# A change to a kernel

A Trainium2 kernel in raw Bass. Each change is traced through the code before it is run; then its result is given, and at the end why.

## The inputs

From the reference program:

~~~python
D_MODEL = 1024
BATCH = 1
SEQ = 256
DEPTH = 1
DEC_BATCH = 8
DEC_SEQ = 1
PAST_LEN = 1024
PAGE_SIZE = 128
HEAD_DIM = 64
A_HEADS = 8
A_WIDTH = A_HEADS * HEAD_DIM
A_DECAY_RANK = 64
A_ICLR_RANK = 64
A_GATE_RANK = 128
A_GN_EPS = 64e-5
B_HEADS = 8
B_KV_HEADS = 2
B_GROUP = B_HEADS // B_KV_HEADS
B_WIDTH = B_HEADS * HEAD_DIM
KV_WIDTH = B_KV_HEADS * HEAD_DIM
CMP_BLOCK = 32
CMP_HIDDEN = 128
SEL_BLOCK = 64
SEL_RATIO = SEL_BLOCK // CMP_BLOCK
TOP_N = 16
WINDOW = 512
Q_BLOCK = 128
FORCE_SCORE = 1e4
N_BUCKETS = 32
MAX_EXACT = N_BUCKETS // 2
MAX_DISTANCE = 1024
N_EXPERTS = 32
TOP_K = 4
D_FF = 1024
SWIGLU_ALPHA = 1.702
SWIGLU_LIMIT = 7.0
MOE_CHUNK = 128
NORM_EPS = 1e-6
NEG_INF = -1e30
A_COLS = (A_WIDTH, A_WIDTH, A_WIDTH, A_DECAY_RANK, A_ICLR_RANK, A_GATE_RANK)
A_PROJ = 3 * A_WIDTH + A_DECAY_RANK + A_ICLR_RANK + A_GATE_RANK
B_PROJ = B_WIDTH + 6 * KV_WIDTH + 3 * B_HEADS
GATE_PROJ = 2 * D_MODEL
MIX_COLS = (A_PROJ, B_PROJ, GATE_PROJ)
~~~

The reference program's inputs, by name, type and shape:

~~~text
x_prompt: float32 [1, 256, 1024]
x_sample: float32 [8, 1, 1024]
cache_cmp_kv: float32 [1, 80, 128, 2, 2, 64]
cache_sel_kv: float32 [1, 80, 128, 2, 2, 64]
state_win_kv: float32 [1, 8, 512, 2, 2, 64]
state_rwkv: float32 [1, 8, 8, 64, 64]
state_rwkv_shift: float32 [1, 8, 1792]
page_table: int32 [8, 8]
norm_attn: float32 [1, 1024]
w_in: float32 [1, 1024, 5144]
mu_shift: float32 [1, 1792]
w0: float32 [1, 512]
w_decay_up: float32 [1, 64, 512]
a0: float32 [1, 512]
w_iclr_up: float32 [1, 64, 512]
w_gate_up: float32 [1, 128, 512]
k_k: float32 [1, 512]
k_a: float32 [1, 512]
r_k: float32 [1, 8, 64]
ln_x_w: float32 [1, 512]
ln_x_b: float32 [1, 512]
pe_cmp_k: float32 [1, 32, 64]
pe_cmp_v: float32 [1, 32, 64]
w_cmp_k1: float32 [1, 2048, 128]
w_cmp_k2: float32 [1, 128, 64]
w_cmp_v1: float32 [1, 2048, 128]
w_cmp_v2: float32 [1, 128, 64]
rel_bias: float32 [32, 8]
w_br_a: float32 [1, 512, 1024]
w_br_b: float32 [1, 512, 1024]
w_out: float32 [1, 1024, 1024]
norm_ffn: float32 [1, 1024]
w_router: float32 [1, 1024, 32]
b_router: float32 [1, 32]
w_up: float32 [1, 32, 1024, 2048]
b_up: float32 [1, 32, 2048]
w_down: float32 [1, 32, 1024, 1024]
b_down: float32 [1, 32, 1024]
norm_final: float32 [1024]
~~~

## The kernel

This version passes the check below. Parts that the changes do not touch are left out, as marked.

~~~python
import math
from contextlib import ExitStack
import numpy as np
import concourse.bass as bass
from concourse import mybir
F32 = mybir.dt.float32
BF16 = mybir.dt.bfloat16
I32 = mybir.dt.int32
U32 = mybir.dt.uint32
ALU = mybir.AluOpType
ACT = mybir.ActivationFunctionType
AX = mybir.AxisListType.X
P = 128
D = 1024
KD = D // P
TP, TS = 256, 8
T = TP + TS
TILES = [(0, P), (P, P), (TP, TS)]
HD = 64
AP_COLS = 1792
NA_T = AP_COLS // P
QT, KVT, GT, MT = 14, 18, 24, 25
NT = 41
CH = 64
NORM_EPS, GN_EPS = 1e-6, 64e-5
NPAGE, PAGE, NB = 8, 128, 8
PAST = NPAGE * PAGE
NEG = -1e30
SCALE = HD ** -0.5
NEXP, TOPK, FF = 32, 4, 1024
# ... lines 31 to 33 left out
SLOTS = 64
MORE = 16
NCHUNK = NEXP + MORE
PRM = {}
# ... lines 38 to 40 left out
    PRM[_n] = _r
    _r += _c
NPRM = _r
def shape_constants():
# ... lines 45 to 73 left out
    rank = np.stack([i[:, None] < i[None, :], np.ones((P, P), bool)], 1).astype(f)
    tok = (P * np.arange(3)[None, :, None] + i[:, None, None]) + np.zeros((1, 1, TOPK), int)
    dest = np.stack([2 * tok + 1, 2 * (TOPK * tok + np.arange(TOPK)) + 1], -1).astype(f)
    pick = (np.arange(NEXP)[:, None] == np.arange(NEXP + 1)[None, :]).astype(f)
    return masks, carry, hot, cmp_seen, cols, samples, numbers, rank, dest, pick
def build(nc, a, o, scratch):
    ctx = ExitStack()
    with ctx:
        stage_sems = []
        def sem(name, lasting=False):
            s = nc.alloc_semaphore(name)
            if not lasting:
                stage_sems.append(s)
            return s
        def clear_semaphores():
# ... lines 89 to 96 stand in the diff
        def stepper(eng, chain):
            def step(ins, signal=None):
                s = signal or chain
                s.n += 1
                ins.then_inc(s.sem, 1)
                eng.wait_ge(s.sem, s.n)
            return step
        act_chain, dve_chain, pool_chain = (Signal(n + "_step", lasting=True) for n in ("act", "dve", "pool"))
        psum = ctx.enter_context(nc.psum_tensor("bank", [P, 8, 512], F32))
        banks = [psum[:, i, :] for i in range(8)]
        masks = sb(ctx, "masks", [P, 3 * P + 11 * CH])
        ident, mean_m, ones_m = (masks[:, P * j:P * j + P] for j in range(3))
        id_m, low_m, up_m, upi_m, level0T_m, *level_m = (masks[:, 3 * P + CH * j:3 * P + CH * j + CH] for j in range(11))
        prm = sb(ctx, "prm", [P, NPRM])
        gain = sb(ctx, "ffn_gain", [P, D])
        R = {}
        after = P
# ... lines 114 to 118 left out
        R["in"] = sem("route_consts_in", True)
        x = sb(ctx, "x", [P, 3, D])
        top_w = sb(ctx, "top_w", [P, 3, TOPK])
        src_row = sb(ctx, "src_row", [P, NCHUNK], U32)
        slot_tw = sb(ctx, "slot_tokens", [P, NCHUNK, 2])
        over = sb(ctx, "overflow", [1, 2 * MORE], I32)
# ... lines 125 to 130 stand in the diff
        outs = Signal("outputs_written", lasting=True)
        win_copied = sem("window_copied", lasting=True)
        yaT = sb(front, "yaT", [P, 4, T])
        C = {}
        def cmp_piece(pool, p):
            src = a["cache_cmp_kv"][0].rearrange("n (q s r) a g d -> (n q s) (r a g d)", q=4, s=8)
            for t in range(2):
                pool.indirect_dma_start(C["raw"][p][:, t, :], None, src,
                                        bass.IndirectOffsetOnAxis(ap=C["idx"][:, p, t:t + 1], axis=0)).then_inc(C["raw_in"][p], 16)
# ... lines 140 to 147 left out
        def rwkv():
# ... lines 149 to 152 left out
            C["hT"] = sb(front, "hT", [P, KD, T])
# ... lines 154 to 163 left out
            with ExitStack() as st:
# ... lines 165 to 171 left out
                br = sb(st, "bt_tok_rb", [P, 16, 2, HD])
# ... lines 173 to 176 left out
        def project(ps, ar, q, wc, av, br, vt, ktt, r, k, v):
            with nc.Block() as block, ExitStack() as st:
                hT = C["hT"]
                w = sb(st, "w_group", [P, 3, KD, 256])
                rows = sb(st, "prm_rows", [NPRM, P])
                ss = sb(st, "square_sums", [P, 3])
# ... lines 183 to 202 left out
                sq, ms, root, xn_ok = sem("squares"), sem("mean_squares"), sem("roots"), sem("xn_ready")
                prmT, pv, hTp, hT_ok = sem("prm_turned"), sem("prev_turned"), sem("h_turned"), sem("h_ready")
                proj, evict = sem("proj_done"), sem("proj_evicted")
                ps_ok, lin, lora, lev = Signal("lora_shift_done"), sem("lora_in_ready"), sem("lora_done"), sem("lora_evicted")
                sq_ok, kkn = sem("kk_squares_ready"), sem("kk_sum_done")
                pre, exps, pv_read = Signal("cum_ready"), sem("exps_done"), Signal("prev_read")
                kvp, kv_ok, shp, sh_ok = sem("kv_turned"), sem("kv_ready"), sem("shift_turned"), sem("shift_ready")
                sh_out = sem("shift_stored")
                smr, smp, sm_ok, sm_st = Signal("sample_ready"), sem("sample_turned"), sem("sample_rows_ready"), sem("sample_stored")
                tin, tokp, tk_a, tk_d = Signal("tok_inputs_ready"), sem("tok_turned"), sem("tok_ready_act"), sem("tok_ready_dve")
# ... lines 213 to 217 left out
                def _(sp):
                    sp.dma_start(x[:, 0, :], a["x_prompt"][0, 0:P, :]).then_inc(x_in, 16)
                    sp.dma_start(x[:, 1, :], a["x_prompt"][0, P:TP, :]).then_inc(x_in, 16)
                    sp.dma_start(x[0:TS, 2, :], a["x_sample"][:, 0, :]).then_inc(x_in, 16)
# ... lines 222 to 233 left out
                    for b, name in enumerate(("cmp", "sel", "win")):
                        for t in range(2):
                            sp.dma_start(o[name + "_p"][0, 0, P * t:P * t + P].rearrange("t a g d -> t (a g d)"),
                                         kvtok[:, t, 256 * b:256 * b + 256]).then_inc(outs.sem, 16)
                        dst = o["win_s"][0, :, 511] if name == "win" else o[name + "_s"][0, :, 0]
                        sp.dma_start(dst.rearrange("t a g d -> t (a g d)"),
                                     kvtok[0:TS, 2, 256 * b:256 * b + 256]).then_inc(outs.sem, 16)
                    outs.n += 16 * 9
                    sp.wait_ge(sm_ok, 6)
                    sp.dma_start(scratch["rwkv_in"].rearrange("c b n -> b c n"), small_rows).then_inc(sm_st, 16)
                    sp.wait_ge(sm_st, 16)
                @block.gpsimd
                def _(pool):
                    pool.dma_start(shift_rows, a["state_rwkv_shift"][0]).then_inc(sh_in, 16)
                    for name, n in (("norm_attn", 8), ("mu_shift", 14), ("w0", 4), ("a0", 4), ("k_k", 4), ("k_a", 4), ("r_k", 4)):
                        src = a[name][0].flatten() if len(a[name].shape) > 2 else a[name][0]
                        pool.dma_start(rows[PRM[name]:PRM[name] + n, :], src.rearrange("(r c) -> r c", c=P)).then_inc(prm_in, 16)
                    pool.dma_start(carry, a["c_carry"]).then_inc(ca_in, 16)
                    pool.wait_ge(sh_ok, 4)
                    pool.dma_start(o["shift_p"][0], shift_out[0:1, :]).then_inc(sh_out, 16)
                    pool.dma_start(o["shift_s"][0], shift_out[1:9, :]).then_inc(sh_out, 16)
                    pool.wait_ge(sh_out, 32)
# ... lines 256 to 322 left out
                def _(dve):
                    step = stepper(dve, dve_chain)
                    tt_, ts_, stt = nc.vector.tensor_tensor, nc.vector.tensor_scalar, nc.vector.scalar_tensor_tensor
# ... lines 326 to 408 left out
                def _(pe):
# ... lines 410 to 441 left out
                    def lora_up(i):
                        cs = slice(P * (i % 4), P * (i % 4) + P)
# ... lines 444 to 468 left out
                    for i in range(6):
                        t0, n = TILES[i // 2]
# ... lines 471 to 501 left out
        def rwkv_chunks(ar, q, bk, wc, av, br, vt, ktt, r, v):
            with nc.Block() as block, ExitStack() as st:
                L, X, Y, AK, RK = (sb(st, "m_" + n, [P, 16, HD]) for n in ("L", "X", "Y", "AK", "RK"))
# ... lines 505 to 527 left out
                def _(sp):
                    heads = lambda t: t.rearrange("b (h d) -> (b h) d", h=8)
                    rows = lambda t, i: t.rearrange("b h i j -> (b h) (i j)")[:, half * HD * i:half * HD * (i + 1)]
                    for i in range(2):
                        ps_ = slice(n * i, n * i + n)
                        sp.dma_start(sS[ps_].rearrange("p i j -> p (i j)"), rows(a["state_rwkv"][0], i)).then_inc(s_in, 16)
                        for c, src in enumerate((0, 1, 2, 3, 5)):
                            sp.dma_start(vec[ps_, c, :], heads(scratch["rwkv_in"][src])).then_inc(s_in, 16)
                        sp.dma_start(val[ps_, :], heads(scratch["rwkv_in"][4])[:, half * i:half * i + half]).then_inc(s_in, 16)
                    cmp_weights(sp, C["w1"], 0, C["w_in"])
                    for i, n_ in enumerate("kv"):
                        sp.dma_start(C["w2"][:, i], a[f"w_cmp_{n_}2"][0]).then_inc(C["w_in"], 16)
                    sp.wait_ge(soe, 1)
                    for g, gs in enumerate(halves_of):
                        sp.dma_start(o["wkv_p"][0, 0].rearrange("(m g) i j -> g i m j", g=2)[g], out_st[gs]).then_inc(wkv_out, 16)
                @block.scalar
                def _(act):
                    copy = lambda dst, src: nc.scalar.activation(dst, src, ACT.Copy)
                    for i in range(N):
                        act.wait_ge(t1d, i + 1)
                        if i >= 2:
                            act.wait_ge(dxd, i - 1)
                        copy(T1[:, 8 * (i % 2):8 * (i % 2) + 8], blocks(i % 2)).then_inc(t1e, 1)
                        if i in (1, 2):
                            tt = i - 1
                            act.wait_ge(akd, tt + 1)
                            copy(av[:, 8 * tt:8 * tt + 8, 1, :], blocks(6 + tt)).then_inc(ake, 1)
                    act.wait_ge(wud, 1)
                    copy(wu[:, 0:8].rearrange("p b c d -> p (b c d)"), psum[:, 0:2, :].rearrange("p a b -> p (a b)")).then_inc(wu_a, 1)
                    for i in range(2):
                        act.wait_ge(nd, i + 1)
                        copy(NS[:, 8 * i:8 * i + 8], blocks(6 + i)).then_inc(ne, 1)
                    act.wait_ge(so, 1)
                    copy(out_st[:], banks[0][:, 0:256].rearrange("p (m t) -> p m t", m=4)).then_inc(soe, 1)
                    act.wait_ge(yd, 1)
                    copy(y[:, :, P:TP].rearrange("p m (c t) -> p c m t", c=2), banks[5].rearrange("p (c m t) -> p c m t", c=2, m=4))
                @block.gpsimd
                def _(pool):
                    step = stepper(pool, pool_chain)
                    tt_ = nc.gpsimd.tensor_tensor
                    pool.wait_ge(C["idx_ok"], 8)
                    cmp_piece(pool, 0)
                    for tt in range(2):
                        bs = slice(8 * tt, 8 * tt + 8)
                        wide = lambda mk: mk[:, None, :].to_broadcast([P, 8, HD])
                        pool.wait_ge(l_ok.sem, tt + 1)
                        step(tt_(X[:, bs], L[:, bs], wide(level_m[0]), ALU.mult))
                        step(tt_(X[:, bs], X[:, bs], wide(id_m), ALU.add), x_ok)
                    for c in range(1, 4):
                        step(tt_(Dg[:, 4 * c:4 * c + 4], id_m[:, None, :].to_broadcast([P, 4, HD]),
                                 wc[:, :, c:c + 1].to_broadcast([P, 4, HD]), ALU.mult), dg_ok)
# ... lines 579 to 828 left out
                    b = scratch["bias"].tensor
# ... lines 830 to 847 left out
                def _(pool):
                    for p in range(1, 8):
                        cmp_piece(pool, p)
                    step = stepper(pool, pool_chain)
                    for m in range(4):
                        pool.wait_ge(aff, m + 1)
                        step(nc.gpsimd.tensor_tensor(y[:, m, :], y[:, m, :], bonus[:, m, :], ALU.add))
                        step(nc.gpsimd.tensor_tensor(yaT[:, m, :], y[:, m, :], C["gate"][:, m, :], ALU.mult))
# ... lines 856 to 1035 left out
        def attend_prompt(sel, rows, qg, yb, B0, B1, gtok, sc_, sel_in, bin_):
            with nc.Block() as block, ExitStack() as st:
# ... lines 1038 to 1056 left out
                def _(sp):
                    sp.dma_start(cseen[:], a["c_cmp_seen"]).then_inc(cin, 16)
                    for g in range(2, NG // 2):
                        sp.wait_ge(mtd, 2 * (g - 1))
                        gate_weights(sp, g)
                    sp.dma_start(sc_["const"][:], a["c_samples"]).then_inc(sc_["in"], 16)
                    sp.dma_start(sc_["bias"], bass.AP(scratch["bias"].tensor, ZERO, [[0, 16], [NX, 8], [1, PAST + 1]])).then_inc(sc_["in"], 16)
                    sp.wait_ge(cin, 16)
                @block.gpsimd
                def _(pool):
                    step = stepper(pool, pool_chain)
                    step(nc.gpsimd.memset(pc[:], 0.0), pc_ok)
                    src = a["cache_sel_kv"][0].rearrange("n (q r) a g d -> (n q) (r a g d)", r=4)
                    step = stepper(pool, pool_chain)
                    step(nc.gpsimd.memset(sc_["Q"], 0.0), sc_["q_ok"])
                    for g, gs in enumerate(halves_of):
                        for j in range(2):
                            for r in range(4):
                                h = 8 * j + 4 * g + r
                                step(nc.gpsimd.tensor_copy(sc_["Q"][gs, 4 * j:4 * j + 4, h], qg[gs, r, TP + 4 * j:TP + 4 * j + 4]), sc_["q_ok"])
                    for s in range(NB):
                        pool.wait_ge(mtd, s + 1)
                        for c in range(2):
                            pool.indirect_dma_start(sel[:, s, c].rearrange("p r n -> p (r n)"), None, src,
                                                    bass.IndirectOffsetOnAxis(ap=rows[:, 2 * s + c:2 * s + c + 1], axis=0)).then_inc(sel_in[s], 16)
                @block.scalar
                def _(act):
# ... lines 1084 to 1091 left out
                    for i, (h, tt) in enumerate(units):
                        nk = P * (tt + 1)
                        act.wait_ge(se_, i + 1)
                        for br in range(2):
                            ins = nc.scalar.activation(s_sb[:, i % 2, br, 0:nk], s_sb[:, i % 2, br, 0:nk], ACT.Exp,
                                                       bias=mx[:, i, br:br + 1], accum_out=den[:, i, br:br + 1])
# ... lines 1098 to 1106 left out
                def _(dve):
                    step = stepper(dve, dve_chain)
                    tt_, ts_, stt = nc.vector.tensor_tensor, nc.vector.tensor_scalar, nc.vector.scalar_tensor_tensor
# ... lines 1110 to 1133 left out
                    def scores(i):
                        h, tt = units[i]
                        nk = P * (tt + 1)
                        bias = (B0, B1)[tt][:, h, ::-1][:, None, :].to_broadcast([P, 2, nk])
# ... lines 1138 to 1168 left out
                def _(pe):
# ... lines 1170 to 1240 left out
                    for i in range(16):
                        lo, n = (0, KD) if i < 8 else (KD // 2 * (i % 2), KD // 2)
# ... lines 1243 to 1248 left out
        def attend_samples(sel, qg, yb, B1, sc_, sel_in, br_in):
            with nc.Block() as block, ExitStack() as st:
                Q, bias, const, c_in = (sc_[z] for z in ("Q", "bias", "const", "in"))
# ... lines 1252 to 1256 left out
                parts = spare[:, 1281:1281 + 16 * HD].rearrange("p (a d) -> p a d", d=HD)
# ... lines 1258 to 1261 left out
                ss, sw, PTc = b1[:, 0:PAST + 1], b1[:, PAST + 1:PAST + 514], b1[:, PAST + 514:PAST + 514 + P]
# ... lines 1263 to 1267 left out
                score, pick, mn = sb(st, "blk_score", [P, 17]), sb(st, "blk_pick", [P, 17]), sb(st, "blk_min", [P, 2])
# ... lines 1269 to 1274 left out
                misc, turned, ev_a, ev_d, acc = (sem("s_" + n) for n in ("misc_scores", "k_turned", "kT_act", "kT_dve", "scores_added"))
# ... lines 1276 to 1287 left out
                def _(sp):
                    for s in range(NB):
                        sp.dma_start(win[s].rearrange("p c n -> p (c n)"),
                                     a["state_win_kv"][0, s].rearrange("(p c) a g d -> p (c a g d)", p=P)).then_inc(w_in, 16)
                    sp.wait_ge(turned, 16)
                    for i, n in enumerate("ab"):
                        for c in range(4):
                            sp.dma_start(sel[:, 4 * i + c, :, :, 0:P], a[f"w_br_{n}"][0][P * c:P * c + P, :].rearrange("p (a b n) -> p a b n", a=2, b=4)).then_inc(br_in, 16)
                    sp.wait_ge(w_in, 16 * NB)
# ... lines 1297 to 1321 left out
                def _(dve):
                    step = stepper(dve, dve_chain)
                    tt_, ts_, stt = nc.vector.tensor_tensor, nc.vector.tensor_scalar, nc.vector.scalar_tensor_tensor
# ... lines 1325 to 1357 left out
                    for c in range(2):
                        part = ss[:, 512 * c:512 * c + 512]
# ... lines 1360 to 1391 left out
                    nc.vector.reduce_sum(y[:], parts.rearrange("p a d -> p d a"), axis=AX).then_inc(y_ok, 1)
                @block.tensor
                def _(pe):
# ... lines 1395 to 1398 left out
                    mmul(banks[0][:, 2 * P:2 * P + 24], one_b, sc_["gtok"][0:TS, 2, :], start=True, stop=True).then_inc(own_d, 1)
# ... lines 1400 to 1414 left out
                    def turn(gi):
                        j, c = groups[gi]
                        for k in range(4):
# ... lines 1418 to 1431 left out
                            mm.then_inc(turned, 1)
# ... lines 1433 to 1439 left out
                    for gi in range(6):
# ... lines 1441 to 1445 left out
                        if gi == 3:
                            pe.wait_ge(cp_ok, 1)
                            mmul(banks[3][:, 128:160], group, sc[:], start=True, stop=True)
                            turned_by_product(banks[3][:, 2 * P:3 * P], sc4[:].rearrange("p a b -> p (a b)"), ident).then_inc(impd, 1)
# ... lines 1450 to 1474 left out
                    for g, gs in enumerate(halves_of):
                        mm = mmul(banks[3 + g][gs, 0:P], y[:], ident, start=True, stop=True)
                    mm.then_inc(yt, 1)
# ... lines 1478 to 1493 stand in the diff
                    for dst, src in ((gain[:], bass.AP(a["norm_ffn"].tensor, 0, [[0, P], [1, D]])),
                                     (R["br"], bass.AP(a["b_router"].tensor, 0, [[0, P], [1, NEXP]])),
                                     (R["wr"], a["w_router"][0].rearrange("(c p) n -> p c n", p=P)),
                                     (R["num"], a["c_numbers"]), (R["rk"], a["c_rank"]), (R["dest"], a["c_dest"])):
# ... lines 1498 to 1503 stand in the diff
                    pool.dma_start(o["win_s"][0, :, 0:511].rearrange("b t a g d -> b (t a g d)"),
                                   a["state_win_kv"][0, :, 1:512].rearrange("b t a g d -> b (t a g d)")).then_inc(win_copied, 16)
                @block.scalar
                def _(act):
# ... lines 1508 to 1530 stand in the diff
                    pe.wait_ge(br_in, 16 * 8)
                    for m in range(KD):
                        if m >= 2:
                            pe.wait_ge(mix_ok, m - 1)
                        for i, src in enumerate((yaT, ybT)):
# ... lines 1536 to 1557 stand in the diff
            work = sb(moe, "ex_work", [P, 8, 512])
            for name, shape, dt in (("ring", [P, 16, 2 * FF], F32), ("bias", [2 * NEXP, 3 * FF], F32), ("pick", [2 * NEXP, NEXP + 1], F32),
                                    ("pick_up", [2 * NEXP, SLOTS], F32), ("pick_down", [2 * NEXP, SLOTS], F32),
# ... lines 1561 to 1568 left out
            for n in ("up_used", "down_used", "x_in", "x_turned", "xT_ready", "up_done", "g_ready", "sig_ready", "h_ready",
                      "h_turned", "hT_ready", "down_done", "y_ready", "tw_read", "back_ready", "comb", "added", "u_read", "idx", "pick_up", "pick_down"):
                S[n] = sem("ex_" + n)
# ... lines 1572 to 1583 stand in the diff
                cnt, extra, base = sb(st, "counts", [P, NEXP]), sb(st, "extra", [P, NEXP]), sb(st, "extra_base", [P, NEXP])
                tmp = sb(st, "route_tmp", [P, NEXP])
# ... lines 1586 to 1668 stand in the diff
                    step(nc.vector.tensor_copy(rank[0:TS, 2, :], banks[5][0:TS, 64:96]))
                    step(nc.vector.tensor_copy(cnt[:], banks[5][:, 96:128]))
                    step(ts_(extra[:], cnt[:], float(SLOTS), None, ALU.is_gt))
# ... lines 1672 to 1690 left out
                    step(stt(ocol[:], first[:], -100.0, ocol[:], ALU.mult, ALU.add))
                    last = lambda ap, n: ap.unsqueeze(3).to_broadcast([P, 3, TOPK, n])
                    step(tt_(xeq[:], num[:, 0:MORE].unsqueeze(1).unsqueeze(1).to_broadcast([P, 3, TOPK, MORE]), last(ocol[:], MORE), ALU.is_equal))
# ... lines 1694 to 1699 stand in the diff
                    for t in range(3):
                        step(ts_(B["iota"][:, P * t:P * t + P], num[:, 0:P], 2.0, float(2 * P * t + 1), ALU.mult, ALU.add))
                    step(tt_(wl[:], upto[:].unsqueeze(1).to_broadcast([1, MORE, NEXP]),
# ... lines 1703 to 1706 left out
                    dve.wait_ge(tab, 1)
                    b7 = banks[6][:, 0:2 * NCHUNK].rearrange("p (a b) -> p a b", a=2)
                    step(ts_(empty[:], b7[:, 0, :], 0.0, 1e6, ALU.is_equal, ALU.mult))
                    step(stt(rows_f[:], b7[:, 0, :], num[:, 2 * P:2 * P + 1], empty[:], ALU.add, ALU.add))
                    step(nc.vector.tensor_copy(src_row[:], rows_f[:]))
                    step(nc.vector.tensor_copy(slot_tw[:].rearrange("p c j -> p j c"), b7))
# ... lines 1713 to 1732 stand in the diff
                            nu = TILES[u][1]
                            mmul(banks[5][0:n, 32 * t:32 * t + 32], rk[0:nu, 0 if u == t else 1, 0:n], asg[0:nu, u, :], start=(u == 0), stop=(u == t))
                    for u, (_, nu) in enumerate(TILES):
                        mm = mmul(banks[5][:, 96:128], rk[0:nu, 1, :], asg[0:nu, u, :], start=(u == 0), stop=(u == 2))
                    mm.then_inc(rkd, 1)
                    for i in range(12):
                        if i % TOPK == 0:
                            pe.wait_ge(cell_ok, i // TOPK + 1)
# ... lines 1741 to 1743 left out
                    mm.then_inc(tab, 1)
# ... lines 1745 to 1749 left out
        def expert_tiles(B, S):
# ... lines 1751 to 1760 left out
            ss = sb(moe, "final_ss", [P, 3])
            sq, ms, root, y_ok = (sem("fin_" + n) for n in ("squares", "ms", "root", "y_ready"))
# ... lines 1763 to 1770 left out
            with nc.Block() as block:
                @block.sync
                def _(sp):
# ... lines 1774 to 1792 left out
                    sp.dma_start(gain[:], bass.AP(a["norm_final"].tensor, 0, [[0, P], [1, D]])).then_inc(g_in, 16)
# ... lines 1794 to 1846 left out
                def _(act):
                    def turned_x(e):
                        act.wait_ge(S["x_turned"], e + 1)
                        nc.scalar.activation(B["xT"][:].rearrange("p a b -> p (a b)"), banks[6][:], ACT.Copy).then_inc(S["xT_ready"], 1)
# ... lines 1851 to 1887 left out
                    def squares(t, n):
# ... lines 1889 to 1987 left out
                def _(pe):
# ... lines 1989 to 1994 left out
                    def turn_h(e):
                        pe.wait_ge(S["h_ready"], e + 1)
                        for k in range(4):
                            mm = nc.tensor.transpose(banks[7][:, P * k:P * k + P], B["h"][:].rearrange("s (p c) -> s c p", c=4)[:, k, :], ident)
                        mm.then_inc(S["h_turned"], 1)
# ... lines 2000 to 2011 left out
                    def up(e, wait, inner=False):
# ... lines 2013 to 2017 left out
                        for n in (0, 2, 1, 3):
                            lo, es = SLOTS * (n % 2), slice(NEXP * (n // 2), NEXP * (n // 2) + NEXP)
                            mmul(banks[n // 2][lo:lo + SLOTS, :], B["pick_up"][es, :], B["bias"][es, 512 * n:512 * n + 512], start=True, stop=False)
                        pe.wait_ge(S["xT_ready"], e + 1)
                        for k in range(KD):
# ... lines 2023 to 2026 left out
                            for n in range(4):
                                lo = SLOTS * (n % 2)
# ... lines 2029 to 2033 left out
                    def down(e, pair, half, wait):
                        pe.wait_ge(S["hT_ready"], e + 1)
# ... lines 2036 to 2074 left out
                    def further(c, e, first):
# ... lines 2076 to 2081 left out
                        pe.wait_ge(xT_ready, c + 1)
                        pe.wait_ge(pick_ok, c + 1)
                        pe.wait_ge(w_in, 256 * (c + 1))
                        for n in range(4):
                            lo = SLOTS * (n % 2)
# ... lines 2087 to 2091 left out
                        pe.wait_ge(h_ready, c + 1)
                        for k in range(4):
                            mm = nc.tensor.transpose(banks[7][:, P * k:P * k + P], B["h"][:, P * k:P * k + P], ident)
                        mm.then_inc(h_turned, 1)
                        pe.wait_ge(hT_ready, c + 1)
                        for n in range(2):
                            lo = SLOTS * n
# ... lines 2099 to 2112 left out
        clear_semaphores()
        attend()
# ... lines 2115 to 2120 stand in the diff
           ("bias", (8, NX), F32), ("h", (T, D), F32)]
INS = ['x_prompt', 'x_sample', 'cache_cmp_kv', 'cache_sel_kv', 'state_win_kv', 'state_rwkv', 'state_rwkv_shift', 'page_table',
# ... lines 2123 to 2129 left out
def kernel(**inputs):
# ... lines 2131 to 2139 left out
    for name, shape in OUTS:
        o[name] = nc.dram_tensor(f"out_{name}", shape, F32, kind="ExternalOutput").ap()
    scratch = {name: nc.dram_tensor(f"scratch_{name}", shape, dt).ap() for name, shape, dt in SCRATCH}
# ... lines 2143 to 2145 left out
~~~

## The check

Each version is built for the chip and then run in the instruction-level simulator with its race detector on. The run must end, and the outputs must be finite and agree with the reference within bounds. A version can fail by a data race, a semaphore race, a deadlock, NaN or inf, wrong values, a read of memory that it has not written, or a refusal by the build. The simulator fills memory that was never written with NaN and refuses most reads of bytes that still belong to an earlier tile. The race detector takes semaphore waits and drains, with what follows from them, as order. Queue order serves between TensorE's matmuls and transposes, except in the row-tile case below; on another engine it does not order a compute instruction's write after an earlier compute instruction's read, whatever the distance. It also counts as data races, when nothing orders them, two engines on one PSUM bank and 32-partition quadrant, reads included; two matmuls from different row tiles of one tiling mode into one bank and quadrant; and two Pool instructions in which different Q7 cores both read or both write the same 16 partitions, the cores being counted from each operand's start partition. A wait on an engine's compute instruction covers its earlier compute instructions. Most reads of SBUF or PSUM bytes last written under another tensor's name are refused, padding included.

## Change 1, to the kernel above

~~~diff
--- before.py
+++ after.py
@@ -89,8 +89,8 @@
             nc.clear_and_free_semaphores(list(stage_sems))
             stage_sems.clear()
             nc.all_engine_barrier()
-        def sb(stack, name, shape, dt=F32):
-            return stack.enter_context(nc.sbuf_tensor(name, shape, dt))
+        def sb(stack, name, shape, dt=F32, side=None):
+            return stack.enter_context(nc.sbuf_tensor(name, shape, dt, side=side))
         class Signal:
             def __init__(self, name, lasting=False):
                 self.sem, self.n = sem(name, lasting), 0
@@ -125,6 +125,8 @@
         def col(name, j=0):
             return prm[:, PRM[name] + j:PRM[name] + j + 1]
         moe = ctx.enter_context(ExitStack())
+        bridge = ctx.enter_context(ExitStack())
+        M = {}
         front = ctx.enter_context(ExitStack())
         pT = sb(front, "pT", [P, NT, T])
         kvtok = sb(front, "kvtok", [P, 3, 768])
@@ -1478,16 +1480,22 @@
         def merge(sel, br_in):
             with nc.Block() as block, ExitStack() as st:
                 mix = sb(st, "mixed", [P, KD, T])
-                oT = sb(st, "outT", [P, KD, T])
+                M["xT"] = sb(bridge, "x_T", [P, KD, T], side="right")
+                M["part"] = sb(bridge, "logit_parts", [P, 2, T], side="right")
+                M["fold"] = sb(bridge, "fold", [P, 2 * NEXP], side="right")
+                xT, part, fold, wr = M["xT"], M["part"], M["fold"], R["wr"]
+                twice = kvtok[:, 0, 0:P]
+                sqT = pT[:, MT:MT + KD, :]
                 ta, tb = (C["gate"][:, 2 * i:2 * i + 2, :] for i in range(2))
-                ab, mix_ok, od, oe, td, te = (sem("mg_" + n) for n in
-                                                    ("ab", "mix_ready", "out", "outT_ready", "turned", "x_ready"))
+                ab, mix_ok, od, oe, twice_ok, wr_ok, sqd, partd, part_a, part_d, x_clear = (sem("mg_" + n) for n in (
+                    "ab", "mix_ready", "out", "xT_ready", "twice_ready", "router_scaled", "squares", "parts", "logits_read", "squares_read", "x_cleared"))
                 root_w = sb(st, "table_of_root", [P, 1])
                 wo_in, x_again = sem("mg_w_out_in"), sem("x_in_again")
                 @block.sync
                 def _(sp):
                     for c in range(KD):
                         sp.dma_start(sel[:, c, :, :, P:256], a["w_out"][0][P * c:P * c + P, :].rearrange("p (a b n) -> p a b n", a=2, b=4)).then_inc(wo_in, 16)
+                    sp.wait_ge(x_clear, 1)
                     for t, (t0, n) in enumerate(TILES):
                         src = a["x_prompt"][0, t0:t0 + n, :] if t < 2 else a["x_sample"][:, 0, :]
                         sp.dma_start(x[0:n, t, :], src).then_inc(x_again, 16)
@@ -1498,6 +1506,7 @@
                         sp.dma_start(dst, src).then_inc(R["in"], 16)
                 @block.gpsimd
                 def _(pool):
+                    nc.gpsimd.memset(x[:, 2, :], 0.0).then_inc(x_clear, 1)
                     pool.wait_ge(wo_in, 16 * KD)
                     pool.wait_ge(x_again, 48)
                     pool.wait_ge(R["in"], 16 * 6)
@@ -1508,23 +1517,31 @@
                     nc.scalar.activation(root_w[:], ident[:, 0:1], ACT.Sqrt)
                     for m in range(KD):
                         act.wait_ge(od, m + 1)
-                        nc.scalar.activation(oT[:, m, :], banks[m % 2][:, 0:T], ACT.Copy, scale=0.5).then_inc(oe, 1)
+                        nc.scalar.activation(xT[:, m, :], banks[m % 2][:, 0:T], ACT.Copy, scale=0.5).then_inc(oe, 1)
+                    act.wait_ge(partd, 1)
+                    nc.scalar.activation(part[:, 0, :], banks[2][:, 0:T], ACT.Copy).then_inc(part_a, 1)
                 @block.vector
                 def _(dve):
                     step = stepper(dve, dve_chain)
                     tt_, stt = nc.vector.tensor_tensor, nc.vector.scalar_tensor_tensor
+                    nc.vector.tensor_scalar(twice, ident, 2.0, None, ALU.mult).then_inc(twice_ok, 1)
+                    nc.vector.memset(fold[:, NEXP:2 * NEXP], 1.0 / (NEXP * D))
+                    for g in range(4):
+                        gs = slice(NEXP * g, NEXP * g + NEXP)
+                        nc.vector.tensor_copy(fold[gs, 0:NEXP], ident[gs, gs])
                     for m in range(KD):
                         dve.wait_ge(ab, m + 1)
                         step(stt(ta[:, m % 2, :], pT[:, MT + m, :], 1.0, banks[2 * (m % 2)][:, 0:T], ALU.add, ALU.mult))
                         step(stt(tb[:, m % 2, :], pT[:, MT + 8 + m, :], 1.0, banks[2 * (m % 2) + 1][:, 0:T], ALU.add, ALU.mult))
                         tt_(mix[:, m, :], ta[:, m % 2, :], tb[:, m % 2, :], ALU.add).then_inc(mix_ok, 1)
                         dve.wait_ge(mix_ok, m + 1)
-                    dve.wait_ge(x_again, 48)
-                    for i in range(6):
-                        n = TILES[i // 2][1]
-                        cs = slice(512 * (i % 2), 512 * (i % 2) + 512)
-                        dve.wait_ge(td, i + 1)
-                        tt_(x[0:n, i // 2, cs], x[0:n, i // 2, cs], banks[4 + i % 2][0:n, :], ALU.add).then_inc(te, 1)
+                    dve.wait_ge(R["in"], 16 * 6)
+                    tt_(wr[:], wr[:], prm[:, PRM["norm_ffn"]:PRM["norm_ffn"] + KD].unsqueeze(2).to_broadcast([P, KD, NEXP]), ALU.mult).then_inc(wr_ok, 1)
+                    for m in range(KD):
+                        dve.wait_ge(oe, m + 1)
+                        tt_(sqT[:, m, :], xT[:, m, :], xT[:, m, :], ALU.mult).then_inc(sqd, 1)
+                    dve.wait_ge(partd, 2)
+                    nc.vector.tensor_copy(part[:, 1, :], banks[3][:, 0:T]).then_inc(part_d, 1)
                 @block.tensor
                 def _(pe):
                     mmul = nc.tensor.matmul
@@ -1536,22 +1553,31 @@
                             for c in range(4):
                                 mm = mmul(banks[2 * (m % 2) + i][:, 0:T], sel[:, 4 * i + c, m // 4, m % 4, 0:P], src[:, c, :], start=(c == 0), stop=(c == 3))
                         mm.then_inc(ab, 1)
-                    pe.wait_ge(mix_ok, KD)
+                    pe.wait_ge(mix_ok, KD - 1)
                     pe.wait_ge(wo_in, 16 * KD)
+                    pe.wait_ge(x_again, 48)
+                    pe.wait_ge(twice_ok, 1)
                     for m in range(KD):
                         if m >= 2:
                             pe.wait_ge(oe, m - 1)
                         for c in range(KD):
-                            mm = mmul(banks[m % 2][:, 0:T], sel[:, c, m // 4, m % 4, P:256], mix[:, c, :], start=(c == 0), stop=(c == KD - 1))
+                            if m == 0 and c == KD - 1:
+                                pe.wait_ge(mix_ok, KD)
+                            mmul(banks[m % 2][:, 0:T], sel[:, c, m // 4, m % 4, P:256], mix[:, c, :], start=(c == 0), stop=False)
+                        for t, (t0, n) in enumerate(TILES):
+                            mm = mmul(banks[m % 2][:, t0:t0 + n], x[:, t, P * m:P * m + P], twice[:, 0:n], start=False, stop=(t == 2))
                         mm.then_inc(od, 1)
-                    pe.wait_ge(oe, KD)
-                    for i in range(6):
-                        t0, n = TILES[i // 2]
-                        if i >= 2:
-                            pe.wait_ge(te, i - 1)
-                        for j in range(4):
-                            mm = nc.tensor.transpose(banks[4 + i % 2][0:n, P * j:P * j + P], oT[:, 4 * (i % 2) + j, t0:t0 + n], ident)
-                        mm.then_inc(td, 1)
+                    pe.wait_ge(wr_ok, 1)
+                    for m in range(KD):
+                        gs = slice(NEXP * (m % 4), NEXP * (m % 4) + NEXP)
+                        pe.wait_ge(oe, m + 1)
+                        mm = mmul(banks[2][gs, 0:T], wr[:, m, :], xT[:, m, :], start=(m < 4), stop=(m >= 4))
+                    mm.then_inc(partd, 1)
+                    for m in range(KD):
+                        gs = slice(NEXP * (m % 4), NEXP * (m % 4) + NEXP)
+                        pe.wait_ge(sqd, m + 1)
+                        mm = mmul(banks[3][gs, 0:T], R["rk"][:, 1, 0:NEXP], sqT[:, m, :], start=(m < 4), stop=(m >= 4))
+                    mm.then_inc(partd, 1)
         B, S = {}, {}
         def expert_buffers():
             front.close()
@@ -1572,12 +1598,13 @@
         def route():
             with nc.Block() as block, ExitStack() as st:
                 h = B["rows"]
-                hT = sb(st, "h_T", [P, KD, T])
+                row_banks = [banks[i] for i in (0, 1, 2, 3, 7, 0)]
+                xT, lparts, fold = M["xT"], M["part"], M["fold"]
                 wr, br, num, rk, dest = (R[z] for z in ("wr", "br", "num", "rk", "dest"))
-                ss = sb(st, "ffn_ss", [P, 3])
+                ss, top_d = sb(st, "ffn_ss", [P, 3]), sb(st, "top_below", [P, 3, TOPK])
                 lg = sb(st, "logits", [P, 3, NEXP])
                 top, topi, topf = sb(st, "top8", [P, 3, 8]), sb(st, "top8_i", [P, 3, 8], U32), sb(st, "top8_f", [P, 3, 8])
-                nmax, tsum = sb(st, "top_nmax", [P, 3]), sb(st, "top_sum", [P, 3])
+                tsum = sb(st, "top_sum", [P, 3])
                 oh = sb(st, "one_hot", [P, 3, TOPK, NEXP])
                 asg = sb(st, "assigned", [P, 3, NEXP])
                 rank = sb(st, "rank", [P, 3, NEXP])
@@ -1586,83 +1613,83 @@
                 rki, part, slot, ocol, first = (sb(st, "rt_" + n, [P, 3, TOPK]) for n in ("rank_k", "part", "slot", "ocol", "first"))
                 cell = sb(st, "cells", [P, 3, TOPK, 2, NCHUNK])
                 ohr, xeq = sb(st, "one_hot_times", [P, 3, TOPK, NEXP]), sb(st, "extra_hit", [P, 3, TOPK, MORE])
-                hit = hT[:].rearrange("p a b -> p (a b)")[:, 0:3 * TOPK * P].rearrange("p (a b c) -> p a b c", a=3, b=TOPK)
+                hit = xT[:].rearrange("p a b -> p (a b)")[:, 0:3 * TOPK * P].rearrange("p (a b c) -> p a b c", a=3, b=TOPK)
                 rows_f = sb(st, "rows_f", [P, NCHUNK])
                 empty = sb(st, "rows_empty", [P, NCHUNK])
                 ov = sb(st, "over_f", [1, 2 * MORE])
                 wl, upto = sb(st, "over_w", [1, MORE, NEXP]), sb(st, "over_upto", [1, NEXP])
                 warm = sb(st, "table_of_exp", [P, 1])
-                b_in, top_ok = sem("ex_bias_in"), Signal("top_w_cleared")
-                ms, root, h_ok, hg_ok, hTd, hTe, lgd, st_, rkd = (sem("rt_" + n) for n in (
-                    "ms", "root", "h_ready", "hg_ready", "h_turned", "hT_ready", "logits", "stored", "ranks"))
-                sq, asg_ok, mxr, ex, cell_ok, tab, cntd = (sem("rt_" + n) for n in ("squares", "assigned_ready", "max_ready", "exp", "cells_ready", "table", "counts"))
+                b_in, ss_ok = sem("ex_bias_in"), Signal("ss_cleared")
+                ms, root, h_ok, hg_ok, td, te, lgd, st_, rkd = (sem("rt_" + n) for n in (
+                    "ms", "root", "h_scaled", "h_ready", "turned", "x_ready", "logits", "stored", "ranks"))
+                rst_ok, msd, asg_ok, mxr, ex, cell_ok, tab = (sem("rt_" + n) for n in (
+                    "rms_ready", "mean_squares", "assigned_ready", "below_ready", "exp", "cells_ready", "table"))
                 @block.sync
                 def _(sp):
-                    for i in range(2):
-                        es = slice(NEXP * i, NEXP * i + NEXP)
-                        sp.dma_start(B["bias"][es, 0:2 * FF], a["b_up"][0]).then_inc(b_in, 16)
-                        sp.dma_start(B["bias"][es, 2 * FF:3 * FF], a["b_down"][0]).then_inc(b_in, 16)
-                        sp.dma_start(B["pick"][es, :], a["c_pick"]).then_inc(b_in, 16)
                     for q in range(4):
                         sp.dma_start(B["ring"][:, 2 * q:2 * q + 2, :], a["w_up"][0][0, 256 * q:256 * q + 256, :].rearrange("(p c) n -> p c n", c=2)
                                      ).then_inc(S["ring_in"][2 * q], 16)
-                    for t, (t0, n) in enumerate(TILES):
-                        sp.wait_ge(hg_ok, t + 1)
-                        sp.dma_start(scratch["h"][t0:t0 + n, :], h[0:n, t, :]).then_inc(st_, 16)
                     for e in range(2):
                         for j in range(2):
                             slot = 8 + 4 * e + 2 * j
                             sp.dma_start(B["ring"][:, slot:slot + 2, :], a["w_down"][0][e, 512 * j:512 * j + 512, :].rearrange("(p b c) n -> p b (c n)", b=2, c=2)).then_inc(S["ring_in"][slot], 16)
-                    sp.wait_ge(st_, 48)
-                    sp.wait_ge(b_in, 96)
+                @block.gpsimd
+                def _(pool):
+                    for i in range(2):
+                        es = slice(NEXP * i, NEXP * i + NEXP)
+                        pool.dma_start(B["bias"][es, 0:2 * FF], a["b_up"][0]).then_inc(b_in, 16)
+                        pool.dma_start(B["bias"][es, 2 * FF:3 * FF], a["b_down"][0]).then_inc(b_in, 16)
+                        pool.dma_start(B["pick"][es, :], a["c_pick"]).then_inc(b_in, 16)
+                    pool.wait_ge(rst_ok, 1)
+                    for t, (t0, n) in enumerate(TILES):
+                        pool.wait_ge(te, 2 * t + 2)
+                        nc.gpsimd.tensor_scalar(h[0:n, t, :], x[0:n, t, :], ss[0:n, t:t + 1], None, ALU.mult).then_inc(h_ok, 1)
+                        pool.wait_ge(h_ok, t + 1)
+                        nc.gpsimd.tensor_tensor(h[0:n, t, :], h[0:n, t, :], gain[0:n, :], ALU.mult).then_inc(hg_ok, 1)
+                        pool.wait_ge(hg_ok, t + 1)
+                        pool.dma_start(scratch["h"][t0:t0 + n, :], h[0:n, t, :]).then_inc(st_, 16)
+                    pool.wait_ge(st_, 48)
+                    pool.wait_ge(b_in, 96)
                 @block.scalar
                 def _(act):
-                    for t, (_, n) in enumerate(TILES):
-                        nc.scalar.activation(h[0:n, t, :], x[0:n, t, :], ACT.Square, accum_out=ss[0:n, t:t + 1]).then_inc(sq, 1)
-                    act.wait_ge(ms, 3)
-                    for t, (_, n) in enumerate(TILES):
-                        nc.scalar.activation(ss[0:n, t:t + 1], ss[0:n, t:t + 1], ACT.Sqrt).then_inc(root, 1)
+                    act.wait_ge(ms, 2)
+                    nc.scalar.activation(ss[:], ss[:], ACT.Sqrt).then_inc(root, 1)
                     nc.scalar.activation(warm[:], ident[:, 0:1], ACT.Exp)
-                    act.wait_ge(top_ok.sem, 1)
+                    for i in range(6):
+                        n = TILES[i // 2][1]
+                        act.wait_ge(td, i + 1)
+                        nc.scalar.activation(x[0:n, i // 2, 512 * (i % 2):512 * (i % 2) + 512], row_banks[i][0:n, :], ACT.Copy).then_inc(te, 1)
                     act.wait_ge(mxr, 1)
-                    for t, (_, n) in enumerate(TILES):
-                        nc.scalar.activation(top_w[0:n, t, :], top[0:n, t, 0:TOPK], ACT.Exp, bias=nmax[0:n, t:t + 1],
-                                             accum_out=tsum[0:n, t:t + 1]).then_inc(ex, 1)
+                    nc.scalar.activation(top_w[:], top_d[:], ACT.Exp).then_inc(ex, 1)
                 @block.vector
                 def _(dve):
                     step = stepper(dve, dve_chain)
                     tt_, ts_, stt = nc.vector.tensor_tensor, nc.vector.tensor_scalar, nc.vector.scalar_tensor_tensor
                     red = nc.vector.reduce_sum
-                    dve.wait_ge(R["in"], 16 * 6)
-                    for k in range(KD):
-                        dve.wait_ge(hTd, k + 2)
-                        ts_(hT[:, k, 0:TP], banks[k % 2][:, 0:TP], col("norm_ffn", k), None, ALU.mult).then_inc(hTe, 1)
-                    tt_(hT[:, :, TP:T], banks[6][:, 0:KD * TS].rearrange("p (k t) -> p k t", t=TS),
-                        prm[:, PRM["norm_ffn"]:PRM["norm_ffn"] + KD].unsqueeze(2).to_broadcast([P, KD, TS]), ALU.mult).then_inc(hTe, 1)
-                    dve.wait_ge(sq, 3)
+                    means = lambda lo, hi, n: banks[4][0:n, 0:3 * 2 * NEXP].rearrange("p (t c) -> p t c", t=3)[:, lo:hi, NEXP]
+                    step(nc.vector.memset(ss[:], 1.0), ss_ok)
+                    step(nc.vector.memset(lg[:], 0.0))
+                    step(nc.vector.memset(rank[:], 0.0))
+                    dve.wait_ge(msd, 1)
+                    ts_(ss[:, 0:2], means(0, 2, P), NORM_EPS, None, ALU.add).then_inc(ms, 1)
+                    ts_(ss[0:TS, 2:3], means(2, 3, TS), NORM_EPS, None, ALU.add).then_inc(ms, 1)
+                    dve.wait_ge(root, 1)
+                    nc.vector.reciprocal(ss[:], ss[:]).then_inc(rst_ok, 1)
+                    dve.wait_ge(rst_ok, 1)
+                    dve.wait_ge(lgd, 1)
                     for t, (_, n) in enumerate(TILES):
-                        ts_(ss[0:n, t:t + 1], ss[0:n, t:t + 1], 1.0 / D, NORM_EPS, ALU.mult, ALU.add).then_inc(ms, 1)
-                    dve.wait_ge(root, 3)
-                    for t, (_, n) in enumerate(TILES):
-                        step(nc.vector.reciprocal(ss[0:n, t:t + 1], ss[0:n, t:t + 1]))
-                        stt(h[0:n, t, :], x[0:n, t, :], ss[0:n, t:t + 1], gain[0:n, :], ALU.mult, ALU.mult).then_inc(hg_ok, 1)
-                    step(nc.vector.memset(lg[:], 0.0))
-                    step(nc.vector.memset(top_w[:], 0.0), top_ok)
-                    step(nc.vector.memset(rank[:], 0.0))
-                    for t, (_, n) in enumerate(TILES):
-                        dve.wait_ge(lgd, t + 1)
-                        step(stt(lg[0:n, t, :], banks[2 + t][0:n, 0:NEXP], ss[0:n, t:t + 1], br[0:n, :], ALU.mult, ALU.add))
+                        step(stt(lg[0:n, t, :], banks[4][0:n, 2 * NEXP * t:2 * NEXP * t + NEXP], ss[0:n, t:t + 1], br[0:n, :], ALU.mult, ALU.add))
                         step(nc.vector.max(top[:, t, :], lg[:, t, :]))
                         step(nc.vector.max_index(topi[:, t, :], top[:, t, :], lg[:, t, :]))
-                    ts_(nmax[:], top[:, :, 0], -1.0, None, ALU.mult).then_inc(mxr, 1)
+                    tt_(top_d[:], top[:, :, 0:TOPK], top[:, :, 0:1].to_broadcast([P, 3, TOPK]), ALU.subtract).then_inc(mxr, 1)
                     step(nc.vector.tensor_copy(topf[:], topi[:]))
                     step(tt_(oh[:], num[:, 0:NEXP].unsqueeze(1).unsqueeze(1).to_broadcast([P, 3, TOPK, NEXP]), topf[:, :, 0:TOPK].unsqueeze(3).to_broadcast([P, 3, TOPK, NEXP]), ALU.is_equal))
                     red(asg[:], oh[:].rearrange("p t k e -> p t e k"), axis=AX).then_inc(asg_ok, 1)
                     step(tt_(cell[:, :, :, 0, 0:NEXP], oh[:], dest[:, :, :, 0].unsqueeze(3).to_broadcast([P, 3, TOPK, NEXP]), ALU.mult))
-                    dve.wait_ge(ex, 3)
-                    for t, (_, n) in enumerate(TILES):
-                        step(nc.vector.reciprocal(tsum[0:n, t:t + 1], tsum[0:n, t:t + 1]))
-                        step(ts_(top_w[0:n, t, :], top_w[0:n, t, :], tsum[0:n, t:t + 1], None, ALU.mult))
+                    dve.wait_ge(ex, 1)
+                    step(red(tsum[:], top_w[:], axis=AX))
+                    step(nc.vector.reciprocal(tsum[:], tsum[:]))
+                    step(tt_(top_w[:], top_w[:], tsum[:].unsqueeze(2).to_broadcast([P, 3, TOPK]), ALU.mult))
                     step(tt_(cell[:, :, :, 1, 0:NEXP], oh[:], top_w[:].unsqueeze(3).to_broadcast([P, 3, TOPK, NEXP]), ALU.mult))
                     dve.wait_ge(rkd, 1)
                     step(nc.vector.tensor_copy(rank[:, 0:2, :].rearrange("p a b -> p (a b)"), banks[5][:, 0:64]))
@@ -1694,6 +1721,7 @@
                     for j in range(2):
                         step(tt_(cell[:, :, :, j, 0:NEXP], cell[:, :, :, j, 0:NEXP], last(first[:], NEXP), ALU.mult))
                         step(tt_(cell[:, :, :, j, NEXP:NCHUNK], xeq[:], last(top_w[:] if j else dest[:, :, :, 0], MORE), ALU.mult))
+                    dve.wait_ge(td, 6)
                     for t in range(3):
                         tt_(hit[:, t], num[:, P:2 * P].unsqueeze(1).to_broadcast([P, TOPK, P]), slot[:, t].unsqueeze(2).to_broadcast([P, TOPK, P]),
                             ALU.is_equal).then_inc(cell_ok, 1)
@@ -1713,20 +1741,18 @@
                 @block.tensor
                 def _(pe):
                     mmul = nc.tensor.matmul
-                    for k in range(KD):
-                        mm = nc.tensor.transpose(banks[6][:, TS * k:TS * k + TS], x[0:TS, 2, P * k:P * k + P], ident[0:TS, 0:TS])
-                    mm.then_inc(hTd, 1)
-                    for k in range(KD):
-                        if k >= 2:
-                            pe.wait_ge(hTe, k - 1)
-                        for t in range(2):
-                            mm = nc.tensor.transpose(banks[k % 2][:, P * t:P * t + P], x[:, t, P * k:P * k + P], ident)
-                        mm.then_inc(hTd, 1)
-                    pe.wait_ge(hTe, KD + 1)
-                    for t, (t0, n) in enumerate(TILES):
-                        for k in range(KD):
-                            mm = mmul(banks[2 + t][0:n, 0:NEXP], hT[:, k, t0:t0 + n], wr[:, k, :], start=(k == 0), stop=(k == KD - 1))
-                        mm.then_inc(lgd, 1)
+                    for lo, signal in ((1, msd), (0, lgd)):
+                        for t, (t0, n) in enumerate(TILES):
+                            mm = mmul(banks[4][0:n, 2 * NEXP * t + NEXP * lo:2 * NEXP * t + NEXP * lo + NEXP], lparts[:, lo, t0:t0 + n],
+                                      fold[:, NEXP * lo:NEXP * lo + NEXP], start=True, stop=True)
+                        mm.then_inc(signal, 1)
+                    for i in range(6):
+                        t0, n = TILES[i // 2]
+                        if i == 5:
+                            pe.wait_ge(te, 1)
+                        for j in range(4):
+                            mm = nc.tensor.transpose(row_banks[i][0:n, P * j:P * j + P], xT[:, 4 * (i % 2) + j, t0:t0 + n], ident)
+                        mm.then_inc(td, 1)
                     pe.wait_ge(asg_ok, 1)
                     for t, (t0, n) in enumerate(TILES):
                         for u in range(t + 1):
@@ -2115,6 +2141,7 @@
         clear_semaphores()
         expert_buffers()
         route()
+        bridge.close()
         experts()
 CONST_NAMES = ("c_masks", "c_carry", "c_hot", "c_cmp_seen", "c_cols", "c_samples", "c_numbers", "c_rank", "c_dest", "c_pick")
 SCRATCH = [("rwkv_in", (6, TS, 512), F32), ("rwkv_out", (TS, 512), F32),
~~~

### Trace

1. The hunks, in order.
 - `sb` gains `side`. `bridge` and `M` are new.
 - merge allocations: `x_T` [128, 8, 264], `logit_parts` [128, 2, 264] and `fold` [128, 64] replace `outT`. `twice` lies over `kvtok`, `sqT` over `pT[:, MT:MT+8]`. Semaphores change.
 - merge sync and Pool: a memset of `x[:, 2, :]` signals `x_clear`, and the x loads wait for it.
 - merge ACT: `xT` from banks 0/1, `part[:, 0]` from bank 2.
 - merge DVE: `twice`, `fold`, scaled `wr`, squares, and `part[:, 1]` from bank 3.
 - merge PE: x is added through `twice` in banks 0/1, with partial sums in banks 2 and 3. The transposes go.
 - route allocations: `h_T` and `nmax` go; `top_d`, `row_banks` and new semaphores come.
 - route sync, Pool, ACT and DVE: means and logits come from bank 4, x comes back from `row_banks`, Pool forms h, and the softmax is batched.
 - route DVE: `hit` now overlies `xT` and waits `td` 6.
 - route PE: six bank 4 matmuls, then six transpose groups.
 - `bridge.close()` after `route()`.

2. Space. During merge, `outT` (8448 bytes per partition) gives way to 8448 + 2112 + 256 = 10816, a growth of 2368. In route, `h_T` (8448) is gone and the bridge stays. Growth is small and the total cannot be formed from the printed lines.

3. x in merge. Is row padding read unwritten by `x[:, t, P*m:P*m+P]` with all 128 rows at t=2? `memset(x[:, 2, :], 0.0).then_inc(x_clear, 1)` covers it, `sp.wait_ge(x_clear, 1)` precedes the 8-row load, and PE waits `x_again` 48. The moving operand `twice[:, 0:8]` then yields 2x for eight tokens. ACT's `scale=0.5` gives 0.5·(the `w_out` product of mix) + x. The arithmetic closes.

4. Accumulation in banks 0/1. For m=0, c=0 starts over columns 0:264, setting those columns' bits. The x products at columns 0:128, 128:256 and 256:264 use `start=False` and add. PE enters at `mix_ok` 7: trips 0..6 are done, and trip 6 was the last in banks 0/1. Trip 7 uses banks 2/3, and `mix[:, 7]` is guarded by `pe.wait_ge(mix_ok, KD)` before c=7. At m=2 the wait is `oe` 1, at m=7 it is `oe` 6. Closed.

5. Bank 2 partials. DVE's reads of banks 2 and 3 in the mix trips precede its `wr_ok`, which PE awaits. m=0..3 start in quadrants 0..3 and m=4..7 add in the same quadrants. A zero region is bank by quadrant, as the Trainium skill's PSUM page states, so the four starts do not clear each other. `partd` 1 releases ACT on bank 2 while PE moves to bank 3, a different bank. `partd` 2 releases DVE on bank 3. PE alone increments it. Clean.

6. `wr` and `rk`: DVE waits `R["in"]` 96 before scaling `wr` in place, and PE waits `wr_ok`, so `R["rk"][:, 1, 0:32]` has landed as well. `sqT` overwrites pT columns whose last reads were stepped. `fold` is read only in route, past the block end and the clearing barrier.

7. `twice` over `kvtok`: could the nine output DMAs from `kvtok` still be reading? They signal `outs`, whose wait is in lines left out; this stays a doubt here.

8. Route means. Each row of the bank 3 sums repeats one of four group sums over 32 rows, so the 128-row product with 1/(32·1024) gives total/1024. Column 64t + 32 is where lo=1 writes, and `means` picks index 32 of each 64. Shapes and values agree.

9. Bank 4 ordering. PE runs `for lo, signal in ((1, msd), (0, lgd))`. Trip lo=1 writes columns 32:64, 96:128 and 160:192 of bank 4, and the third matmul signals `msd`. Trip lo=0 at once writes columns 0:32, 64:96 and 128:160 of the same bank, on partitions 0..127 for t=0 and t=1 and 0..7 for t=2. No wait stands between the trips.
 On the other side, DVE runs `dve.wait_ge(msd, 1)` and then `ts_(ss[:, 0:2], means(0, 2, P), ...)`, reading bank 4 on all four quadrants, and then `means(2, 3, TS)` on quadrant 0. Does anything order these reads against the lo=0 matmuls? `msd` orders only the lo=1 writes before the reads. `lgd` is awaited by DVE later, after `rst_ok`, so it does not precede these reads. PE waits on neither `ms` nor `rst_ok`; its next wait in route is `te` 1 at i=5, after the lo=0 matmuls. The columns are disjoint, but the Trainium skill's PSUM page says collisions go by bank and quadrant, disjoint columns included, and the check counts the same. The pair is unordered: a PE write and a DVE read on bank 4, quadrants 0..3. This is a data race.

10. Remaining route places.
 - `row_banks` is 0, 1, 2, 3, 7, 0; the reuse of bank 0 at i=5 waits `te` 1.
 - ACT's writes of x follow `td`, and Pool's reads follow `te` 2, 4, 6.
 - Pool's scalar `ss` follows `rst_ok`, and its in-place second step waits `h_ok`.
 - The `ss` memset to 1.0 fills rows 8..127 of the third column before Sqrt takes the whole tile.
 - `lg` is zeroed, so rows above 8 at t=2 give finite exponentials.
 - `hit` over `xT` follows `td` 6, after the last transposes.
 - The later logit reads of bank 4 follow `lgd`, with no further PE writes to bank 4 among the printed lines.

11. Weighing. One certain fault is found: in route, DVE's mean reads of bank 4 and the lo=0 logit matmuls into the same bank and quadrants have no order either way. It does not depend on data, and no wait closes it on any schedule. The `side="right"` allocations and the hidden `outs` wait are lesser doubts that nothing printed turns into a failure. The forecast is a data race by PSUM bank conflict.

Verdict before the run: it fails with a data race (chance of passing: 4 in 100).

### Result

The version failed with a data race.

~~~text
PsumBankConflict: PSUM bank conflict (core 0): DVE READ(bank) and the earlier PE WRITE(bank) both use PSUM bank 4, partitions 0-31, and nothing orders them: the earlier instruction is PE instruction #2300 and engine DVE is only synchronized with PE instructions through #2298.
Prior Instruction I-5049 :  PE Matmult out=[dt.float32@bank_set+2112:[[4096, 128], [1, 32]]] in=[dt.float32@fold_set:[[64, 128], [1, 32]], dt.float32@logit_parts_set+128:[[528, 128], [1, 128]]] start_tensor_calc=True stop_tensor_calc=True tile_size=(128, 128) tile_position=(0, 0) 
Current Instruction I-4914 : DVE TensorScalarPtr wait:S[rt_mean_squares]>=1 out=[dt.float32@ffn_ss_set:[[3, 128], [1, 2]]] in=[dt.float32@bank_set+2080:[[4096, 128], [64, 2]], 0.000001] op0=AluOpType.add reverse0=False op1=AluOpType.bypass reverse1=False apply_transpose=False is_tensor_scalar_addr=False is_scalar_tensor_tensor=False is_tensor_tensor_scan=False negate_second_output=False  update:S[rt_ms]++1
~~~

## Trying a fix

Step 9 found this. The message's PE `Matmult` at `bank_set+2112` is the t=1 logit product in bank 4, column 64; the DVE read at `bank_set+2080` starts at mean column 32. PE must wait for both mean reads, counted by `ms` 2, before trip lo=0.

~~~diff
--- before.py
+++ after.py
@@ -1743,4 +1743,6 @@
                     mmul = nc.tensor.matmul
                     for lo, signal in ((1, msd), (0, lgd)):
+                        if lo == 0:
+                            pe.wait_ge(ms, 2)
                         for t, (t0, n) in enumerate(TILES):
                             mm = mmul(banks[4][0:n, 2 * NEXP * t + NEXP * lo:2 * NEXP * t + NEXP * lo + NEXP], lparts[:, lo, t0:t0 + n],
~~~

`ms` reaches 2 only after both DVE mean reads complete, so every lo=0 write to bank 4 follows them. The wait makes no cycle: DVE needs only `msd`, which PE signals at the end of trip lo=1. ACT waits for the same count, and nothing resets it inside the block. No space or product changes. The remaining risk is a later fault in route or the experts, or a wrong value, that the first stop hid. Chance of passing: 87 in 100.

The patched version passed the check.

The run confirms that ordering the mean reads before trip lo=0 clears the reported race and that no second fault stops the check; the patched version was not run on a chip. The patch cures the fault. It gives up the overlap of both mean reads with the logit products and the first transposes queued behind them. Placing the means in bank 5, whose next printed PE writes follow `asg_ok`, could keep that overlap.

## Why change 1 failed

The deciding rule is that two engines' accesses to one PSUM bank and 32-partition quadrant need an order even when their columns are disjoint; the check and the Trainium skill's PSUM page both state it.

Before the change each token tile's logits had their own bank in `banks[2 + t]`, and the mean squares came from ACT's `accum_out`, so no means lay beside them.

On a chip, an overlap in time would raise `PSUM_COLLISION` and can corrupt the read, by that page. Whether these two overlap is a matter of timing, not run.

The trace in hindsight. The forecast was right, and step 9 decided it. Its column ranges recount correctly, and the reported pair is among those it named.

Step 7 left the `outs` wait over `kvtok` open because its lines are left out, and step 2 could form no space total. The failing version was built and reached route in the simulator, and the patched version keeps the bridge buffers and `twice`, so neither doubt became a failure in this check.

To carry over. When a change packs two matmul results into one PSUM bank and quadrant, check that another engine's reads of either result are ordered against the other result's matmuls, even when one engine reads both, as DVE does here; disjoint columns of one bank and quadrant do not separate them.
